# Priming the expert-output staging semaphores with an initial credit and shifting their waits

A Trainium2 kernel in raw Bass, reviewed for correctness before it was run.

## The reference

~~~python
import math
import jax, jax.numpy as jnp
from jax import lax
import numpy as np
D_MODEL = 1024
BATCH = 1
SEQ = 128
DEPTH = 1
DEC_BATCH = 1
DEC_SEQ = 512
PAST_LEN = 128
GRID_W = 64
N_HEADS = 4
D_QK = 64
D_V = 128
ATTN_W = N_HEADS * D_V
CONV_W = D_MODEL - ATTN_W
CONV_K = 3
IN_W = 3 * ATTN_W + 3 * CONV_W
N_GROUPS = 4
EXP_PER_GROUP = 4
N_EXPERTS = N_GROUPS * EXP_PER_GROUP
TOP_K = 2
D_EXPERT = 512
ROPE_BASE = 10000.0
Q_BLOCK = 128
EPS = 1e-6
kernel_name = "hymba_diffattn_shortconv_hiermoe_dit_step"
def rmsnorm(x, g):
    xf = x.astype(jnp.float32)
    y = xf * lax.rsqrt(jnp.mean(xf * xf, axis=-1, keepdims=True) + EPS)
    return (y * g.astype(jnp.float32)).astype(x.dtype)
def adaln(cond, w_mod, b_mod):
    m = jnp.einsum('nd,de->ne', jax.nn.silu(cond), w_mod) + b_mod
    return jnp.split(m[:, None, :], 6, axis=-1)
def axial_rope_tables(L):
    n_rows = L // GRID_W
    row = jnp.repeat(jnp.arange(n_rows), GRID_W).astype(jnp.float32)
    col = jnp.tile(jnp.arange(GRID_W), n_rows).astype(jnp.float32)
    nf = D_QK // 4
    inv = ROPE_BASE ** (-jnp.arange(nf, dtype=jnp.float32) / nf)
    ar = row[:, None] * inv
    ac = col[:, None] * inv
    ang = jnp.concatenate([ar, ar, ac, ac], axis=-1)
    return jnp.cos(ang), jnp.sin(ang)
def apply_axial_rope(x, cos, sin):
    x4 = x.reshape(x.shape[:-1] + (2, 2, D_QK // 4))
    rot = jnp.stack([-x4[..., 1, :], x4[..., 0, :]], axis=-2).reshape(x.shape)
    c = cos[:, None, :]
    s = sin[:, None, :]
    return (x.astype(jnp.float32) * c + rot.astype(jnp.float32) * s).astype(x.dtype)
def diff_attention(q, k, v, lam):
    B, H, Lq, _ = q.shape
    nb = Lq // Q_BLOCK
    scale = 1.0 / math.sqrt(D_QK)
    qb = q.reshape(B, H, nb, Q_BLOCK, 2 * D_QK).transpose(2, 0, 1, 3, 4)
    k1, k2 = k[..., :D_QK], k[..., D_QK:]
    def block(qi):
        s1 = jnp.einsum('bhqd,bhkd->bhqk', qi[..., :D_QK], k1).astype(jnp.float32) * scale
        s2 = jnp.einsum('bhqd,bhkd->bhqk', qi[..., D_QK:], k2).astype(jnp.float32) * scale
        p = jax.nn.softmax(s1, axis=-1) - lam * jax.nn.softmax(s2, axis=-1)
        return jnp.einsum('bhqk,bhkd->bhqd', p.astype(v.dtype), v)
    o = lax.map(block, qb)
    return o.transpose(1, 2, 0, 3, 4).reshape(B, H, Lq, D_V)
def short_conv(u, w):
    return lax.conv_general_dilated(
        u, w[:, None, :].astype(u.dtype), window_strides=(1,), padding=((1, 1),),
        dimension_numbers=('NWC', 'WIO', 'NWC'), feature_group_count=u.shape[-1])
def token_mixer(h, p, lam, lam_init, rope, ctx_kv):
    B, L, _ = h.shape
    z = jnp.einsum('bld,de->ble', h, p['w_in'])
    q, k, v, gb, gc, u = jnp.split(
        z, [ATTN_W, 2 * ATTN_W, 3 * ATTN_W, 3 * ATTN_W + CONV_W, 3 * ATTN_W + 2 * CONV_W], axis=-1)
    q = q.reshape(B, L, N_HEADS, 2, D_QK).transpose(0, 2, 1, 3, 4)
    k = k.reshape(B, L, N_HEADS, 2, D_QK).transpose(0, 2, 1, 3, 4)
    v = v.reshape(B, L, N_HEADS, D_V).transpose(0, 2, 1, 3)
    if rope is not None:
        q = apply_axial_rope(q, rope[0], rope[1])
        k = apply_axial_rope(k, rope[0], rope[1])
    q = q.reshape(B, N_HEADS, L, 2 * D_QK)
    k = k.reshape(B, N_HEADS, L, 2 * D_QK)
    if ctx_kv is not None:
        k_all = jnp.concatenate([ctx_kv[0].astype(k.dtype), k], axis=2)
        v_all = jnp.concatenate([ctx_kv[1].astype(v.dtype), v], axis=2)
    else:
        k_all, v_all = k, v
    o = diff_attention(q, k_all, v_all, lam)
    o = rmsnorm(o, p['subln_g']) * (1.0 - lam_init)
    o = o.transpose(0, 2, 1, 3).reshape(B, L, ATTN_W)
    y_conv = gb * short_conv(gc * u, p['conv_w'])
    out = jnp.einsum('ble,ed->bld', jnp.concatenate([o, y_conv], axis=-1), p['w_o'])
    return out, k, v
def hier_moe(h, p):
    B, L, D = h.shape
    t = h.reshape(B * L, D)
    pg = jax.nn.softmax(jnp.einsum('td,dg->tg', t, p['w_rg']).astype(jnp.float32), axis=-1)
    g_sel = jnp.argmax(pg, axis=-1)
    p_sel = jnp.max(pg, axis=-1, keepdims=True)
    le = jnp.einsum('td,de->te', t, p['w_re']).astype(jnp.float32).reshape(-1, N_GROUPS, EXP_PER_GROUP)
    le_sel = jnp.einsum('tg,tge->te', jax.nn.one_hot(g_sel, N_GROUPS, dtype=jnp.float32), le)
    wt, idx = lax.top_k(jax.nn.softmax(le_sel, axis=-1), TOP_K)
    wt = wt / jnp.sum(wt, axis=-1, keepdims=True) * p_sel
    eidx = g_sel[:, None] * EXP_PER_GROUP + idx
    gate = jnp.sum(jax.nn.one_hot(eidx, N_EXPERTS, dtype=jnp.float32) * wt[..., None], axis=1)
    y = jnp.zeros((B * L, D), jnp.float32)
    for e in range(N_EXPERTS):
        a = jax.nn.silu(t @ p['w_eg'][e]) * (t @ p['w_eu'][e])
        y = y + gate[:, e:e + 1] * (a @ p['w_ed'][e]).astype(jnp.float32)
    return y.astype(h.dtype).reshape(B, L, D)
def layer(x, mod, p, lam, lam_init, rope, ctx_kv):
    shift1, scale1, gate1, shift2, scale2, gate2 = mod
    h = rmsnorm(x, p['g_pre1']) * (1 + scale1) + shift1
    out, k, v = token_mixer(h, p, lam, lam_init, rope, ctx_kv)
    x = x + gate1 * rmsnorm(out, p['g_post1'])
    h = rmsnorm(x, p['g_pre2']) * (1 + scale2) + shift2
    x = x + gate2 * rmsnorm(hier_moe(h, p), p['g_post2'])
    return x, k, v
def setup_inputs(seed: int = 0) -> dict:
    key = jax.random.key(seed)
    ks = jax.random.split(key, 26)
    def nrm(k, shape, s):
        return jax.random.normal(k, shape, jnp.float32) * s
    D = D_MODEL
    return {
        "x_prompt": nrm(ks[0], (BATCH, SEQ, D), 1.0),
        "x_sample": nrm(ks[1], (DEC_BATCH, DEC_SEQ, D), 1.0),
        "cache_k": nrm(ks[2], (DEC_BATCH, DEPTH, N_HEADS, PAST_LEN, 2 * D_QK), 1.0),
        "cache_v": nrm(ks[3], (DEC_BATCH, DEPTH, N_HEADS, PAST_LEN, D_V), 1.0),
        "c": nrm(ks[4], (DEC_BATCH, D), 1.0),
        "c_ctx": nrm(ks[5], (D,), 1.0),
        "w_mod": nrm(ks[6], (DEPTH, D, 6 * D), 0.5 * D ** -0.5),
        "b_mod": nrm(ks[7], (DEPTH, 6 * D), 0.02),
        "g_pre1": 1.0 + nrm(ks[8], (DEPTH, D), 0.02),
        "g_post1": 1.0 + nrm(ks[9], (DEPTH, D), 0.02),
        "g_pre2": 1.0 + nrm(ks[10], (DEPTH, D), 0.02),
        "g_post2": 1.0 + nrm(ks[11], (DEPTH, D), 0.02),
        "w_in": nrm(ks[12], (DEPTH, D, IN_W), D ** -0.5),
        "conv_w": nrm(ks[13], (DEPTH, CONV_K, CONV_W), CONV_K ** -0.5),
        "lambda_q1": nrm(ks[14], (DEPTH, D_QK), 0.1),
        "lambda_k1": nrm(ks[15], (DEPTH, D_QK), 0.1),
        "lambda_q2": nrm(ks[16], (DEPTH, D_QK), 0.1),
        "lambda_k2": nrm(ks[17], (DEPTH, D_QK), 0.1),
        "subln_g": 1.0 + nrm(ks[18], (DEPTH, D_V), 0.02),
        "w_o": nrm(ks[19], (DEPTH, D, D), D ** -0.5),
        "w_router_group": nrm(ks[20], (DEPTH, D, N_GROUPS), D ** -0.5),
        "w_router_expert": nrm(ks[21], (DEPTH, D, N_EXPERTS), D ** -0.5),
        "w_exp_gate": nrm(ks[22], (DEPTH, N_EXPERTS, D, D_EXPERT), D ** -0.5),
        "w_exp_up": nrm(ks[23], (DEPTH, N_EXPERTS, D, D_EXPERT), D ** -0.5),
        "w_exp_down": nrm(ks[24], (DEPTH, N_EXPERTS, D_EXPERT, D), D_EXPERT ** -0.5),
    }
def reference(x_prompt, x_sample, cache_k, cache_v, c, c_ctx, w_mod, b_mod,
              g_pre1, g_post1, g_pre2, g_post2, w_in, conv_w,
              lambda_q1, lambda_k1, lambda_q2, lambda_k2, subln_g, w_o,
              w_router_group, w_router_expert, w_exp_gate, w_exp_up, w_exp_down):
    rope = axial_rope_tables(x_sample.shape[1])
    xp = x_prompt
    xs = x_sample
    new_k = []
    new_v = []
    for l in range(DEPTH):
        lam_init = 0.8 - 0.6 * math.exp(-0.3 * l)
        lam = (jnp.exp(jnp.sum(lambda_q1[l].astype(jnp.float32) * lambda_k1[l].astype(jnp.float32)))
               - jnp.exp(jnp.sum(lambda_q2[l].astype(jnp.float32) * lambda_k2[l].astype(jnp.float32)))
               + lam_init)
        p = {
            'w_in': w_in[l], 'w_o': w_o[l], 'conv_w': conv_w[l], 'subln_g': subln_g[l],
            'g_pre1': g_pre1[l], 'g_post1': g_post1[l], 'g_pre2': g_pre2[l], 'g_post2': g_post2[l],
            'w_rg': w_router_group[l], 'w_re': w_router_expert[l],
            'w_eg': w_exp_gate[l], 'w_eu': w_exp_up[l], 'w_ed': w_exp_down[l],
        }
        mod_ctx = adaln(c_ctx[None, :], w_mod[l], b_mod[l])
        mod_lat = adaln(c, w_mod[l], b_mod[l])
        xp, kp, vp = layer(xp, mod_ctx, p, lam, lam_init, None, None)
        new_k.append(kp)
        new_v.append(vp)
        xs, _, _ = layer(xs, mod_lat, p, lam, lam_init, rope, (cache_k[:, l], cache_v[:, l]))
    new_cache_k = jnp.stack(new_k, axis=1)
    new_cache_v = jnp.stack(new_v, axis=1)
    return (xp, xs, new_cache_k, new_cache_v)
_drawn_inputs = setup_inputs
def setup_inputs(seed=0):
    import zlib
    import numpy as np
    out = dict(_drawn_inputs(seed))
    spreads = {}
    factors = {'g_post2': 23.811, 'lambda_q1': 10.934}
    for name, (base, spread) in spreads.items():
        noise = np.random.default_rng([zlib.crc32(name.encode()), seed]).standard_normal(out[name].shape)
        drawn = base * np.exp(spread * noise) if base else spread * noise
        out[name] = __import__('jax').numpy.asarray(drawn.astype(out[name].dtype))
    for name, factor in factors.items():
        out[name] = (out[name] * factor).astype(out[name].dtype)
    return out
~~~

## The kernel before

This version passed the check below.

Parts that the change does not touch are left out, as marked.

~~~python
import math
from contextlib import ExitStack
import concourse.bass as bass
from concourse import mybir
F32 = mybir.dt.float32
I32 = mybir.dt.int32
U32 = mybir.dt.uint32
ALU = mybir.AluOpType
ACT = mybir.ActivationFunctionType
AX = mybir.AxisListType.X
P = 128
D = 1024
KC = D // P
L_LAT, L_CTX, L_PAST = 512, 128, 128
TB = (L_LAT + L_CTX) // P
CTX = TB - 1
TOK = TB * P
H, DV, DQ = 4, 128, 64
KEYS = L_PAST + L_LAT
N = 512
NEXP, GROUPS, EPG, FE = 16, 4, 4, 512
EPS = 1e-6
SCALE = 1.0 / math.sqrt(DQ)
LAM_INIT = 0.8 - 0.6 * math.exp(-0.3 * 0)
BIG = 1e30
SLOTS_RING = 6
N_MOD, N_IN, N_O = 6 * D // N, 6, 2
MOD_EARLY = 4
N_PRE = N_MOD + N_IN + N_O
MAX_TILES = NEXP + (2 * TOK - 1) // P
MAX_PAIRS = (MAX_TILES + 1) // 2
XS_TILES = 2 * MAX_PAIRS + 1
def build(nc, a):
# ... lines 34 to 39 left out
    mod_d = nc.dram_tensor("mod_rows", [2, 6 * D], F32).ap()
    xs_d = nc.dram_tensor("expert_rows", [XS_TILES * P, D], F32).ap()
    os_d = xs_d
    ctx = ExitStack()
    with ctx:
        def sb(name, shape, dt=F32):
            return ctx.enter_context(nc.sbuf_tensor(name, shape, dt))
        def sem(name):
            return ctx.enter_context(nc.semaphore(name))
# ... lines 49 to 63 left out
        ps = ctx.enter_context(nc.psum_tensor("ps", [P, 8, N], F32))
# ... lines 65 to 71 left out
        V = qkv[:, 5632:5632 + 6 * N].rearrange("p (b n) -> p b n", b=6)
        bc = qkv[:, 0:8 * D].rearrange("p (v c d) -> p v c d", v=4, c=2)
        def col(i, n=1):
            return small[:, i:i + n]
        condc = col(0, 16).rearrange("p (k c) -> p k c", c=2)
        condr = col(16, 16).rearrange("p (c k) -> p c k", c=2)
        gpre1 = col(32, 8)
        A1 = col(40, 16).rearrange("p (c k) -> p c k", c=2)
        B1 = col(56, 16).rearrange("p (c k) -> p c k", c=2)
        convw = col(72, 12).rearrange("p (t c) -> p t c", t=3)
        ssq, rt, rstd = col(84, 5), col(89, 5), col(94, 5)
        subg = col(99)
        nlam = col(100)
        epsc = col(101)
        lamw = col(102, 4)
        gate = col(106, 10).rearrange("p (j b) -> p j b", j=2)
        mx = col(116, 4).rearrange("p (u c) -> p u c", c=2)
        nm = col(120, 4).rearrange("p (u c) -> p u c", c=2)
        sm = col(124, 4).rearrange("p (u c) -> p u c", c=2)
        rc = col(128, 4).rearrange("p (u c) -> p u c", c=2)
        nr2 = col(132, 2)
        ss2, rt2, rs2 = col(134, 5), col(139, 5), col(144, 5)
        ss3, rt3, rs3 = col(149, 5), col(154, 5), col(159, 5)
        ss4, rt4, rs4 = col(164, 5), col(169, 5), col(174, 5)
        logit = sb("logits", [P, TB, GROUPS + NEXP])
        lamv = hT_mem[:, 0:4 * DQ].rearrange("p (v d) -> p v d", v=4)
        lamp = hT_mem[:, 4 * DQ:6 * DQ].rearrange("p (v d) -> p v d", v=2)
        loaded = [sem(f"panel_loaded{i}") for i in range(SLOTS_RING)]
        S = {n: sem(n) for n in (
# ... lines 101 to 107 left out
            "oh_ready cum_mm slots steer_ready zero_src zeroed scattered "
            "xs_in0 xs_in1 xs_tr xT_act xT_dve g_mm u_mm sil act_a a_tr aT_ev dn_mm o_act o_dve os_out0 os_out1 "
            "gath0 gath1 ysq yrt yout y_dma dve_chain act_chain pool_chain").split()}
        pre = ([("mod", c) for c in range(MOD_EARLY)] + [("in", c) for c in range(N_IN)]
# ... lines 112 to 124 left out
        MODST = {}
# ... lines 126 to 130 left out
        UNITS = [(h, b) for h in range(H) for b in range(TB)]
# ... lines 132 to 148 left out
        CU = work[:, 640:640 + TOK + 4]
        CUl, CUc = CU[:, 0:L_LAT + 2], CU[:, L_LAT + 2:TOK + 4]
        rw = {}
        at = [0]
        def rwork(name, n):
            rw[name] = work[:, 1024 + at[0]:1024 + at[0] + n]
            at[0] += n
        for name, n in (("gm", 5), ("eq", 20), ("oh", 20), ("dg", 20), ("eg", 20), ("sg", 5), ("ps", 5), ("E", 80),
                        ("o1", 80), ("o2", 80), ("m1", 5), ("m2", 5), ("d2", 5), ("e2", 5), ("t80", 80), ("f", 5),
                        ("A", 80), ("R", 80), ("nt", 16), ("st", 16), ("b2", 16), ("r", 5), ("bA", 5), ("bB", 5),
                        ("tt", 16), ("cmp", 160), ("tile", 16), ("np", 1), ("io8", 16), ("e128", 16)):
            rwork(name, n)
        assert at[0] <= 1024
        def yg(b, j):
            return ring[:, b, j * D:(j + 1) * D]
        block = ctx.enter_context(nc.Block())
        @block.sync
        def _(sp):
            def wait_used(n):
                kind, c = pre[n]
                if kind == "mod":
                    sp.wait_ge(S["mod_mm"], c + 1)
                elif kind == "o":
                    sp.wait_ge(S["wo_mm"], TB)
                elif c < 3:
                    sp.wait_ge(S["z_mm"], TB * (c + 1))
                else:
                    sp.wait_ge(S["conv_mm"], 12)
            sp.dma_start(x[:, 0:4, :], a["x_sample"].rearrange("b (t p) d -> p (b t) d", p=P)).then_inc(S["x_lat_in"], 16)
            sp.dma_start(x[:, CTX, :], a["x_prompt"][0, :, :]).then_inc(S["x_ctx_in"], 16)
            for n, (kind, c) in enumerate(pre):
                src = {"mod": w_mod, "in": w_in, "o": w_o}[kind]
                if n >= SLOTS_RING:
                    wait_used(n - SLOTS_RING)
                sp.dma_start(panel(n), src[:, :, c * N:(c + 1) * N]).then_inc(loaded[n % SLOTS_RING], 16)
            def expert_panels(p, e, i=None):
                for j, src in enumerate((w_eg, w_eu, w_ed)):
                    n = moe_panel(p, j)
                    s = n % SLOTS_RING
                    if i is None:
                        wait_used(n - SLOTS_RING)
                    else:
                        sp.wait_ge(S[("g_mm", "u_mm", "dn_mm")[j]], 2 * i + p + 1)
                    out = ring[:, s, :].rearrange("p (k n) -> p k n", k=KC if j < 2 else 4)
                    if i is None:
                        sp.dma_start(out, src[e, :, :, :]).then_inc(loaded[s], 16)
                    else:
                        sp.dma_start(out, src[bass.ds(e, 1), :, :, :].rearrange("a p k n -> p (a k) n")).then_inc(loaded[s], 16)
            expert_panels(0, 0)
            expert_panels(1, 1)
            sp.wait_ge(S["scattered"], 16 * 2 * TB)
            sp.dma_start(xtile[0], xs_d[0:P, :]).then_inc(S["xs_in0"], 16)
            sp.dma_start(xtile[1], xs_d[P:2 * P, :]).then_inc(S["xs_in1"], 16)
            sp.wait_ge(S["steer_ready"], 1)
            later = sp.value_load(steer[0:1, 30:31], min_val=NEXP // 2 - 1, max_val=MAX_PAIRS - 1)
            with sp.Fori(0, later) as i:
                for p in range(2):
                    sp.wait_ge(S["xs_tr"], 2 * i + p + 1)
                    sp.dma_start(xtile[p], xs_d[bass.ds(2 * P * i + (2 + p) * P, P), :]).then_inc(S[f"xs_in{p}"], 16)
                    e = sp.value_load(steer[0:1, bass.ds(2 * i + p + 2, 1)], min_val=0, max_val=NEXP - 1)
                    expert_panels(p, e, i)
            sp.wait_ge(S["xs_tr"], 2 * later + 1)
            sp.dma_start(xtile[0], xs_d[bass.ds(2 * P * later + 2 * P, P), :]).then_inc(S["xs_in0"], 16)
        @block.gpsimd
        def _(pool):
            pool.memset(ident[:, :], 0.0).then_inc(S["pool_chain"], 1)
            pool.memset(tri[:, :], 1.0).then_inc(S["pool_chain"], 1)
            pool.memset(ones[:, :], 1.0).then_inc(S["consts"], 1)
            pool.memset(epsc, EPS).then_inc(S["consts"], 1)
            pool.wait_ge(S["pool_chain"], 2)
            pool.affine_select(out=ident[:, :], in_=ident[:, :], compare_op=ALU.not_equal, fill=1.0, base=0,
                               pattern=[[-1, P]], channel_multiplier=1).then_inc(S["consts"], 1)
            pool.affine_select(out=tri[:, :], in_=tri[:, :], compare_op=ALU.is_gt, fill=0.0, base=0,
                               pattern=[[1, P]], channel_multiplier=-1).then_inc(S["consts"], 1)
            pool.iota(iota[:, 0:16], pattern=[[1, 16]], base=0, channel_multiplier=0,
                      allow_small_or_imprecise_dtypes=True).then_inc(S["consts"], 1)
            pool.wait_ge(S["wo_mm"], 1)
            pool.memset(zero_rows, 0.0).then_inc(S["zero_src"], 1)
            pool.wait_ge(S["zero_src"], 1)
            for t in range(XS_TILES):
                for j in range(2):
                    pool.dma_start(xs_d[t * P:(t + 1) * P, j * 512:(j + 1) * 512], zero_rows).then_inc(S["zeroed"], 16)
            pool.wait_ge(S["zeroed"], 32 * XS_TILES)
            pool.wait_ge(S["slots"], 1)
            for b in range(TB):
                for j in range(2):
                    pool.indirect_dma_start(out=xs_d[:, :], out_offset=bass.IndirectOffsetOnAxis(ap=idx[:, j, b:b + 1], axis=0),
                                            in_=h2[:, b, :], in_offset=None).then_inc(S["scattered"], 16)
            pool.wait_ge(S["steer_ready"], 1)
            pairs = pool.value_load(steer[0:1, 31:32], min_val=NEXP // 2, max_val=MAX_PAIRS)
            pool.wait_ge(S["os_out0"], 16 * pairs)
            pool.wait_ge(S["os_out1"], 16 * pairs)
            pool.tensor_tensor(col(180), epsc, epsc, ALU.add).then_inc(S["pool_chain"], 1)
            pool.wait_ge(S["pool_chain"], 3)
            for b in range(TB):
                for j in range(2):
                    pool.indirect_dma_start(out=yg(b, j), out_offset=None, in_=os_d[:, :],
                                            in_offset=bass.IndirectOffsetOnAxis(ap=idx[:, j, b:b + 1], axis=0)
                                            ).then_inc(gathered[b], 16)
        @block.scalar
        def _(act):
            n_chain = [0]
            def link(ins):
                n_chain[0] += 1
                ins.then_inc(S["act_chain"], 1)
                act.wait_ge(S["act_chain"], n_chain[0])
            with nc.allow_non_contiguous_dma(reason="vectors of the model dimension as columns"):
                act.dma_start(condr[:, 0, :], a["c"].rearrange("b (k p) -> p (b k)", p=P)).then_inc(S["cond_in"], 16)
                act.dma_start(condr[:, 1, :], a["c_ctx"].rearrange("(k p) -> p k", p=P)).then_inc(S["cond_in"], 16)
                def stage_mod(c):
                    brow, grow, _ = mod_mem(c)
                    act.dma_start(brow, a["b_mod"][:, c * N:(c + 1) * N].broadcast_to([2, N])).then_inc(S[f"modst{c % 2}"], 16)
                    if c in norm_of:
                        act.dma_start(grow, a[norm_of[c]][:, (c % 2) * N:(c % 2 + 1) * N].broadcast_to([2, N])).then_inc(S[f"modst{c % 2}"], 16)
                stage_mod(0)
                stage_mod(1)
                act.dma_start(gpre1, a["g_pre1"].rearrange("l (k p) -> p (l k)", p=P)).then_inc(S["gpre_in"], 16)
                for t in range(3):
                    act.dma_start(convw[:, t, :], a["conv_w"][0, t, :].rearrange("(c p) -> p c", p=P)).then_inc(S["convw_in"], 16)
                act.dma_start(subg, a["subln_g"].rearrange("l p -> p l")).then_inc(S["subg_in"], 16)
                for v, n in enumerate(("lambda_q1", "lambda_k1", "lambda_q2", "lambda_k2")):
                    act.dma_start(lamv[:, v, :], a[n].broadcast_to([P, DQ])).then_inc(S["lam_in"], 16)
                for t in range(2):
                    act.dma_start(rope[:, :, t, :], a["rope"][t, :, :].rearrange("(t p) d -> p t d", p=P)).then_inc(S["rope_in"], 16)
                act.dma_start(wr[:, :, 0:GROUPS], a["w_router_group"].rearrange("l (k p) n -> p (l k) n", p=P)).then_inc(S["wr_in"], 16)
                act.dma_start(wr[:, :, GROUPS:], a["w_router_expert"].rearrange("l (k p) n -> p (l k) n", p=P)).then_inc(S["wr_in"], 16)
                act.dma_start(ck, a["cache_k"].rearrange("b l h p d -> p (b l h) d")).then_inc(S["ck_in"], 16)
            act.wait_ge(S["cond_in"], 32)
            nc.scalar.activation(condc.rearrange("p k c -> p c k"), condr, ACT.Silu).then_inc(S["silu_done"], 1)
            act.wait_ge(S["x_lat_in"], 16)
            act.wait_ge(S["x_ctx_in"], 16)
            act.wait_ge(S["consts"], 5)
            for b in range(TB):
                ins = nc.scalar.activation(xn[:, b, :], x[:, b, :], ACT.Square, accum_out=ssq[:, b:b + 1])
            link(ins)
            nc.scalar.activation(rt, ssq, ACT.Sqrt, bias=epsc, scale=1.0 / D).then_inc(S["rms1"], 1)
            act.wait_ge(S["lam_prod"], 1)
            nc.scalar.activation(lamw[:, 2:4], lamw[:, 0:2], ACT.Exp).then_inc(S["lam_exp"], 1)
            for c in range(2, MOD_EARLY):
                act.wait_ge(S["mod_row"], c - 1)
                if c - 2 < MOD_EARLY:
                    act.wait_ge(S["col_mm"], c - 1)
                stage_mod(c)
            act.wait_ge(S["a1_ready"], 1)
            for k in range(KC):
                act.wait_ge(S["h_tr"], k + 1)
                nc.scalar.activation(hT[:, k, 0:L_LAT], ps[:, 2 * (k % 2), :], ACT.Identity,
                                     bias=B1[:, 0, k:k + 1], scale=A1[:, 0, k:k + 1]).then_inc(S["hT_lat"], 1)
            act.wait_ge(S["h_tr"], KC)
            act.dma_start(V[:, 0, :].rearrange("p (h d) -> p h d", h=H), a["cache_v"].rearrange("b l h p d -> p (b l h) d")).then_inc(S["cv_in"], 16)
            def qk_out(g):
                part, b = g // TB, g % TB
                act.wait_ge(S["qk_tr"], g + 1)
                dst = qT[:, :, b * P:(b + 1) * P] if part == 0 else kT[:, :, (b + 1) * P:(b + 2) * P]
                nc.scalar.copy(dst, ps[:, 2 + g % 2, :].rearrange("p (h t) -> p h t", h=H)).then_inc(S["qkT"], 1)
            for g in range(2 * TB):
                qk_out(g)
            for b in range(TB):
                act.wait_ge(S["z_mm"], 2 * TB + b + 1)
                nc.scalar.copy(V[:, b + 1, :], ps[:, (2 * TB + b) % 2, :]).then_inc(S["v_done"], 1)
# ... lines 309 to 332 left out
                                         accum_out=sm[:, u % 2, c:c + 1]).then_inc(S[f"exp{c}"], 1)
            def pt_out(u):
                act.wait_ge(S["p_tr"], u + 1)
                if u >= 2:
                    act.wait_ge(S["pv_mm"], u - 1)
                nk = N if UNITS[u][1] < CTX else L_CTX
                nc.scalar.copy(pt_buf(u)[:, 0:nk], ps[:, 4, 0:nk]).then_inc(S["pt_act"], 1)
            def o_out(u):
                h, b = UNITS[u]
                act.wait_ge(S["pv_mm"], u + 1)
                nc.scalar.copy(catT[:, h, b * P:(b + 1) * P], ps[:, 6 + u % 2, 0:P]).then_inc(S["o_evac"], 1)
            for u in range(len(UNITS) + 2):
                if u < len(UNITS):
                    exps(u)
                if 1 <= u <= len(UNITS):
                    pt_out(u - 1)
                if u >= 2:
                    o_out(u - 2)
            stage_mod(4)
            stage_mod(5)
            for h in range(H):
                act.wait_ge(S["osq_mm"], h + 1)
                nc.scalar.activation(hT_mem[:, 3840:3840 + TOK], psf[:, 1024 * (h % 2):1024 * (h % 2) + TOK],
                                     ACT.Sqrt, bias=epsc, scale=1.0 / DV).then_inc(S["osr"], 1)
                if h < H - 1:
                    act.wait_ge(S["onorm"], h + 1)
            def send_mod(c):
                act.wait_ge(S["mod_row"], c + 1)
                act.dma_start(mod_d[:, c * N:(c + 1) * N], mod_mem(c)[2]).then_inc(S[f"modout{c % 2}"], 16)
            for c in range(MOD_EARLY, N_MOD):
                send_mod(c)
                if c + 2 < N_MOD:
                    stage_mod(c + 2)
            act.wait_ge(S["modout0"], 16 * (N_MOD - MOD_EARLY) // 2)
            act.wait_ge(S["modout1"], 16 * (N_MOD - MOD_EARLY) // 2)
            for v, off in enumerate((2 * D, 3 * D, 4 * D, 5 * D)):
                for c in range(2):
                    act.dma_start(bc[:, v, c, :], mod_d[c:c + 1, off:off + D].broadcast_to([P, D])).then_inc(S[f"bc{2 * v + c}"], 16)
            for b in range(TB):
                act.wait_ge(S["wo_mm"], b + 1)
                if b == 0:
                    act.wait_ge(S["modout0"], 16 * (N_MOD - MOD_EARLY) // 2)
                link(nc.scalar.activation(h2[:, b, :], psf[:, 1024 * (b % 2):1024 * (b % 2) + D], ACT.Square, accum_out=ss2[:, b:b + 1]))
                nc.scalar.activation(rt2[:, b:b + 1], ss2[:, b:b + 1], ACT.Sqrt, bias=epsc, scale=1.0 / D).then_inc(S["rt2s"], 1)
                act.wait_ge(S["x2s"], b + 1)
                link(nc.scalar.activation(h2[:, b, :], x[:, b, :], ACT.Square, accum_out=ss3[:, b:b + 1]))
                nc.scalar.activation(rt3[:, b:b + 1], ss3[:, b:b + 1], ACT.Sqrt, bias=epsc, scale=1.0 / D).then_inc(S["rt3s"], 1)
                act.wait_ge(S["h2_tr"], b + 1)
                if b >= 1:
                    act.wait_ge(S["lg_mm"], b)
                nc.scalar.copy(work[:, 0:1024], psf[:, 2048:3072]).then_inc(S["h2T_ev"], 1)
            act.wait_ge(S["oh_ready"], 1)
            nc.scalar.activation(rw["eg"], rw["dg"], ACT.Exp).then_inc(S["exp0"], 1)
            nc.scalar.activation(rw["e2"], rw["d2"], ACT.Exp).then_inc(S["exp0"], 1)
            act.wait_ge(S["steer_ready"], 1)
            act.wait_ge(S["scattered"], 16 * 2 * TB)
            act.wait_ge(S["xs_tr"], 1)
            nc.scalar.copy(xT.rearrange("p k t -> p (k t)")[:, 0:512], ps[:, 2, :]).then_inc(S["xT_act"], 1)
            pairs = act.value_load(steer[0:1, 31:32], min_val=NEXP // 2, max_val=MAX_PAIRS)
            with act.Fori(0, pairs) as i:
                for p in range(2):
                    act.wait_ge(S["g_mm"], 2 * i + p + 1)
                    nc.scalar.activation(sil, ps[:, 0, :], ACT.Silu).then_inc(S["sil"], 1)
                    act.wait_ge(S["xs_tr"], 2 * i + p + 2)
                    nc.scalar.copy(xT.rearrange("p k t -> p (k t)")[:, 0:512], ps[:, 2, :]).then_inc(S["xT_act"], 1)
                    act.wait_ge(S["a_tr"], 2 * i + p + 1)
                    nc.scalar.copy(aT.rearrange("p k t -> p (k t)"), ps[:, 4, :]).then_inc(S["aT_ev"], 1)
                    act.wait_ge(S["dn_mm"], 2 * i + p + 1)
                    act.wait_ge(S[f"os_out{p}"], 16 * i)
                    nc.scalar.copy(ostage[p][:, 0:N], ps[:, 5, :]).then_inc(S["o_act"], 1)
                    act.wait_ge(S["o_act"], 2 * i + p + 1)
                    act.wait_ge(S["o_dve"], 2 * i + p + 1)
                    act.dma_start(os_d[bass.ds(2 * P * i + p * P, P), :], ostage[p]).then_inc(S[f"os_out{p}"], 16)
            for b in range(TB):
                act.wait_ge(S["ysq"], b + 1)
                link(nc.scalar.activation(yg(b, 1), yg(b, 0), ACT.Square, accum_out=ss4[:, b:b + 1]))
                nc.scalar.activation(rt4[:, b:b + 1], ss4[:, b:b + 1], ACT.Sqrt, bias=epsc, scale=1.0 / D).then_inc(S["yrt"], 1)
            for b in range(TB):
                act.wait_ge(S["yout"], b + 1)
                dst = a["out_lat"][0, b * P:(b + 1) * P, :] if b < CTX else a["out_ctx"][0, :, :]
                act.dma_start(dst, yg(b, 1)).then_inc(S["y_dma"], 16)
            act.wait_ge(S["y_dma"], 16 * TB)
            act.wait_ge(S["cache_out"], 32)
        @block.vector
        def _(dve):
            n_chain = [0]
            def link(ins):
                n_chain[0] += 1
                ins.then_inc(S["dve_chain"], 1)
                dve.wait_ge(S["dve_chain"], n_chain[0])
            tt, ts, stt = nc.vector.tensor_tensor, nc.vector.tensor_scalar, nc.vector.scalar_tensor_tensor
            dve.wait_ge(S["lam_in"], 64)
            link(tt(lamp, lamv[:, 0:4:2, :], lamv[:, 1:4:2, :], ALU.mult))
            nc.vector.reduce_sum(lamw[:, 0:2], lamp, axis=AX).then_inc(S["lam_prod"], 1)
            dve.wait_ge(S["rms1"], 1)
            link(nc.vector.reciprocal(rstd, rt))
            for b in range(TB):
                ts(xn[:, b, :], x[:, b, :], rstd[:, b:b + 1], None, ALU.mult).then_inc(S["xn_ready"], 1)
            dve.wait_ge(S["lam_exp"], 1)
            link(tt(nlam, lamw[:, 3:4], lamw[:, 2:3], ALU.subtract))
            link(ts(nlam, nlam, -LAM_INIT, None, ALU.add))
            def mod_row(c):
                brow, grow, row = mod_mem(c)
                dve.wait_ge(S["mod_mm"], c + 1)
                dve.wait_ge(S[f"modst{c % 2}"], MODST[c])
                if 2 <= c < MOD_EARLY:
                    dve.wait_ge(S["col_mm"], c - 1)
                if c >= MOD_EARLY + 2:
                    dve.wait_ge(S[f"modout{c % 2}"], 16 * ((c - MOD_EARLY) // 2))
                src = ps[0:2, 4 + c % 2, :]
                if c in norm_of:
                    link(tt(row, src, brow, ALU.add))
                    one = 1.0 if c in (8, 9) else 0.0
                    stt(row, row, one, grow, ALU.add, ALU.mult).then_inc(S["mod_row"], 1)
                else:
                    tt(row, src, brow, ALU.add).then_inc(S["mod_row"], 1)
            for c in range(MOD_EARLY):
                mod_row(c)
            dve.wait_ge(S["gpre_in"], 16)
            dve.wait_ge(S["col_mm"], MOD_EARLY)
            cols = ps[:, 6, 0:32].rearrange("p (s k c) -> p s c k", s=2, c=2)
            link(nc.vector.tensor_copy(B1, cols[:, 0, :, :]))
            link(stt(A1[:, 0, :], cols[:, 1, 0, :], 1.0, gpre1, ALU.add, ALU.mult))
            stt(A1[:, 1, :], cols[:, 1, 1, :], 1.0, gpre1, ALU.add, ALU.mult).then_inc(S["a1_ready"], 1)
            dve.wait_ge(S["a1_ready"], 1)
            for k in range(KC):
                dve.wait_ge(S["h_tr"], k + 1)
                ts(hT[:, k, L_LAT:TOK], ps[:, 2 * (k % 2) + 1, 0:P], A1[:, 1, k:k + 1], B1[:, 1, k:k + 1],
                   ALU.mult, ALU.add).then_inc(S["hT_ctx"], 1)
            dve.wait_ge(S["rope_in"], 32)
            for g in range(2 * TB):
                b = g % TB
                src = ps[:, g % 2, :]
                dve.wait_ge(S["z_mm"], g + 1)
                if g >= 2:
                    dve.wait_ge(S["qk_tr"], g - 1)
                if b == CTX:
# ... lines 470 to 582 left out
            first_max(v3("oh"), G, rw["gm"], GROUPS)
            link(tt(v3("dg"), G, bcast(rw["gm"], GROUPS), ALU.subtract))
            oh4 = rw["oh"].rearrange("p (b g o) -> p b g o", b=TB, o=1).broadcast_to([P, TB, GROUPS, EPG])
            v4 = lambda ap: ap.rearrange("p b (g e) -> p b g e", g=GROUPS)
            link(tt(v4(v3("E")), v4(E16), oh4, ALU.mult))
            link(ts(v4(v3("t80")), oh4, -1.0, BIG, ALU.add, ALU.mult))
            link(tt(v3("E"), v3("E"), v3("t80"), ALU.add))
            first_max(v3("o1"), v3("E"), rw["m1"], NEXP)
            link(stt(v3("E"), v3("o1"), -4 * BIG, v3("E"), ALU.mult, ALU.add))
            first_max(v3("o2"), v3("E"), rw["m2"], NEXP)
            link(tt(v3("A"), v3("o1"), v3("o2"), ALU.add))
            tt(rw["d2"], rw["m2"], rw["m1"], ALU.subtract).then_inc(S["oh_ready"], 1)
            dve.wait_ge(S["exp0"], len(UNITS) + 2)
            link(nc.vector.reduce_sum(rw["sg"], v3("eg"), axis=AX))
            link(nc.vector.reciprocal(rw["ps"], rw["sg"]))
            link(ts(rw["m1"], rw["e2"], 1.0, None, ALU.add))
            link(nc.vector.reciprocal(rw["m2"], rw["m1"]))
            link(tt(gate[:, 0, :], rw["m2"], rw["ps"], ALU.mult))
            link(tt(gate[:, 1, :], gate[:, 0, :], rw["e2"], ALU.mult))
            dve.wait_ge(S["cum_mm"], 1)
            link(nc.vector.tensor_copy(v3("R"), ps[:, 7, 0:TB * 16].rearrange("p (b n) -> p b n", b=TB)))
            cntp = ps[:, 7, 80:96]
            link(ts(rw["nt"], cntp, float(P), None, ALU.is_gt))
            for j in range(2, 5):
                link(stt(rw["nt"], cntp, float(P * j), rw["nt"], ALU.is_gt, ALU.add))
            link(nc.vector.tensor_tensor_scan(rw["st"], ones[:, 0:16], rw["nt"], 0.0, ALU.mult, ALU.add))
            link(tt(rw["b2"], rw["st"], rw["nt"], ALU.subtract))
            link(ts(rw["b2"], rw["b2"], float(NEXP - 1), float(P), ALU.add, ALU.mult))
            for j, o in enumerate(("o1", "o2")):
                for out, w in (("r", v3("R")), ("bA", rw["e128"].rearrange("p (o n) -> p o n", o=1).broadcast_to([P, TB, 16])),
                               ("bB", rw["b2"].rearrange("p (o n) -> p o n", o=1).broadcast_to([P, TB, 16]))):
                    link(tt(v3("t80"), v3(o), w, ALU.mult))
                    link(nc.vector.reduce_sum(rw[out], v3("t80"), axis=AX))
                link(tt(rw["bB"], rw["bB"], rw["bA"], ALU.subtract))
                link(stt(rw["bB"], rw["r"], float(P), rw["bB"], ALU.is_ge, ALU.mult))
                link(tt(rw["bA"], rw["bA"], rw["bB"], ALU.add))
                link(tt(rw["r"], rw["r"], rw["bA"], ALU.add))
                link(nc.vector.tensor_copy(idx[:, j, :], rw["r"]))
            dve.wait_ge(S["h2s"], TB)
            nc.vector.tensor_copy(rw["np"], rw["gm"][:, 0:1]).then_inc(S["slots"], 1)
            cmp = rw["cmp"][0:1, :].rearrange("p (t e) -> p t e", t=10)
            link(tt(cmp, rw["st"][0:1, :].rearrange("p (o e) -> p o e", o=1).broadcast_to([1, 10, 16]),
                    iota[0:1, 0:10].rearrange("p (t o) -> p t o", o=1).broadcast_to([1, 10, 16]), ALU.is_le))
            link(nc.vector.reduce_sum(rw["tt"][0:1, 0:10], cmp, axis=AX))
            link(ts(rw["tt"][0:1, 0:10], rw["tt"][0:1, 0:10], float(NEXP - 1), None, ALU.min))
            link(nc.vector.memset(steer[:, :], 0))
            link(nc.vector.tensor_copy(steer[0:1, 16:26], rw["tt"][0:1, 0:10]))
            link(nc.vector.tensor_copy(steer[0:1, 0:16], iota[0:1, 0:16]))
            link(ts(rw["tile"][0:1, 0:5], iota[0:1, 0:5], 2.0, None, ALU.mult))
            link(tt(rw["tile"][0:1, 8:13], rw["st"][0:1, 15:16].broadcast_to([1, 5]), rw["tile"][0:1, 0:5], ALU.is_gt))
            link(nc.vector.reduce_sum(rw["np"][0:1, :], rw["tile"][0:1, 8:13], axis=AX))
            link(ts(rw["np"][0:1, :], rw["np"][0:1, :], float(NEXP // 2), None, ALU.add))
            link(nc.vector.tensor_copy(steer[0:1, 31:32], rw["np"][0:1, :]))
            link(ts(steer[0:1, 30:31], rw["np"][0:1, :], -1.0, None, ALU.add))
            nc.vector.tensor_copy(rw["np"], rw["gm"][:, 0:1]).then_inc(S["steer_ready"], 1)
            dve.wait_ge(S["steer_ready"], 1)
            dve.wait_ge(S["scattered"], 16 * 2 * TB)
            dve.wait_ge(S["xs_tr"], 1)
            nc.vector.tensor_copy(xT.rearrange("p k t -> p (k t)")[:, 512:1024], ps[:, 3, :]).then_inc(S["xT_dve"], 1)
            pairs = dve.value_load(steer[0:1, 31:32], min_val=NEXP // 2, max_val=MAX_PAIRS)
            with dve.Fori(0, pairs) as i:
                for p in range(2):
                    dve.wait_ge(S["sil"], 2 * i + p + 1)
                    dve.wait_ge(S["u_mm"], 2 * i + p + 1)
                    tt(act_rows, ps[:, 1, :], sil, ALU.mult).then_inc(S["act_a"], 1)
                    dve.wait_ge(S["xs_tr"], 2 * i + p + 2)
                    nc.vector.tensor_copy(xT.rearrange("p k t -> p (k t)")[:, 512:1024], ps[:, 3, :]).then_inc(S["xT_dve"], 1)
                    dve.wait_ge(S["dn_mm"], 2 * i + p + 1)
                    dve.wait_ge(S[f"os_out{p}"], 16 * i)
                    nc.vector.tensor_copy(ostage[p][:, N:D], ps[:, 6, :]).then_inc(S["o_dve"], 1)
            for b in range(TB):
                dve.wait_ge(gathered[b], 32)
                link(ts(yg(b, 1), yg(b, 1), gate[:, 1, b:b + 1], None, ALU.mult))
                stt(yg(b, 0), yg(b, 0), gate[:, 0, b:b + 1], yg(b, 1), ALU.mult, ALU.add).then_inc(S["ysq"], 1)
            for b in range(TB):
                c = 1 if b == CTX else 0
                dve.wait_ge(S["yrt"], b + 1)
                link(nc.vector.reciprocal(rs4[:, b:b + 1], rt4[:, b:b + 1]))
                link(stt(yg(b, 0), yg(b, 0), rs4[:, b:b + 1], bc[:, 3, c, :], ALU.mult, ALU.mult))
                tt(yg(b, 1), yg(b, 0), x[:, b, :], ALU.add).then_inc(S["yout"], 1)
        @block.tensor
        def _(pe):
            mm = nc.tensor.matmul
            def mod(c):
                n = place["mod", c]
                panel_ready(pe, n)
                if c >= 2:
                    pe.wait_ge(S["mod_row"], c - 1)
                for k in range(KC):
                    ins = mm(ps[0:2, 4 + c % 2, :], condc[:, k, :], panel(n)[:, k, :], start=(k == 0), stop=(k == KC - 1))
                ins.then_inc(S["mod_mm"], 1)
            def mod_cols(c):
                pe.wait_ge(S["mod_row"], c + 1)
                for j in range(4):
                    o = (4 * c + j) * 2
                    ins = mm(ps[:, 6, o:o + 2], mod_mem(c)[2][:, j * P:(j + 1) * P], ident[0:2, 0:2], start=True, stop=True)
                ins.then_inc(S["col_mm"], 1)
            pe.wait_ge(S["consts"], 5)
            pe.wait_ge(S["silu_done"], 1)
            mod(0)
            for c in range(1, MOD_EARLY):
                mod(c)
                mod_cols(c - 1)
            mod_cols(MOD_EARLY - 1)
            pe.wait_ge(S["xn_ready"], TB)
            for k in range(KC):
                if k >= 2:
                    pe.wait_ge(S["hT_lat"], k - 1)
                    pe.wait_ge(S["hT_ctx"], k - 1)
                for b in range(4):
                    nc.tensor.transpose(ps[:, 2 * (k % 2), b * P:(b + 1) * P], xn[:, b, k * P:(k + 1) * P], ident[:, :])
                nc.tensor.transpose(ps[:, 2 * (k % 2) + 1, 0:P], xn[:, CTX, k * P:(k + 1) * P], ident[:, :]).then_inc(S["h_tr"], 1)
            pe.wait_ge(S["hT_lat"], KC)
            pe.wait_ge(S["hT_ctx"], KC)
            def transpose_rows(g):
                pe.wait_ge(S["roped"], g + 1)
                if g >= 2:
                    pe.wait_ge(S["qkT"], g - 1)
                for h in range(H):
                    ins = nc.tensor.transpose(ps[:, 2 + g % 2, h * P:(h + 1) * P], qr(g)[:, h * P:(h + 1) * P], ident[:, :])
                ins.then_inc(S["qk_tr"], 1)
            for g in range(3 * TB):
                part, b = g // TB, g % TB
                n = place["in", part]
                if b == 0:
                    panel_ready(pe, n)
                if 2 <= g < 2 * TB + 2:
                    pe.wait_ge(S["roped"], g - 1)
                elif g >= 2:
                    pe.wait_ge(S["v_done"], g - 2 * TB - 1)
                for k in range(KC):
                    ins = mm(ps[:, g % 2, :], hT[:, k, b * P:(b + 1) * P], panel(n)[:, k, :], start=(k == 0), stop=(k == KC - 1))
                ins.then_inc(S["z_mm"], 1)
                if 1 <= g <= 2 * TB:
                    transpose_rows(g - 1)
            pe.wait_ge(S["ck_in"], 16)
            for h in range(H):
# ... lines 720 to 825 left out
            A = rw["A"].rearrange("p (b n) -> p b n", b=TB)
# ... lines 827 to 839 left out
            x_transposes(0)
            pairs = pe.value_load(steer[0:1, 31:32], min_val=NEXP // 2, max_val=MAX_PAIRS)
            with pe.Fori(0, pairs) as i:
                for p in range(2):
                    t = 2 * i + p
# ... lines 845 to 870 left out
_INS = ["x_prompt", "x_sample", "cache_k", "cache_v", "c", "c_ctx", "w_mod", "b_mod", "g_pre1", "g_post1", "g_pre2",
        "g_post2", "w_in", "conv_w", "lambda_q1", "lambda_k1", "lambda_q2", "lambda_k2", "subln_g", "w_o",
        "w_router_group", "w_router_expert", "w_exp_gate", "w_exp_up", "w_exp_down"]
_OUTS = [("out_ctx", (1, 128, 1024)), ("out_lat", (1, 512, 1024)),
# ... lines 875 to 884 left out
def kernel(**inputs):
# ... lines 886 to 890 left out
    for name in _INS:
        v = np.ascontiguousarray(inputs[name])
        arrays[f"in_{name}"] = v
        aps[name] = nc.dram_tensor(f"in_{name}", v.shape, mybir.dt.from_np(v.dtype), kind="ExternalInput").ap()
    arrays["rope"] = rope_tables()
    aps["rope"] = nc.dram_tensor("rope", arrays["rope"].shape, F32, kind="ExternalInput").ap()
    for name, shape in _OUTS:
        aps[name] = nc.dram_tensor(name, shape, F32, kind="ExternalOutput").ap()
# ... lines 899 to 902 left out
~~~

## The change

The expert loop stages each output tile in `ostage[p]` and stores it by DMA, with `os_out0` and `os_out1` telling ScalarE, VectorE and GpSimd when a staging buffer is free or all stores have landed. The change gives each semaphore one credit of 16 at kernel start, from two small GpSimd memsets. Every wait is raised by 16, so the first trip waits for a positive value like all later ones. The protocol and the data movement otherwise stay as they were.

~~~diff
--- before.py
+++ after.py
@@ -214,8 +214,10 @@
             pool.memset(ident[:, :], 0.0).then_inc(S["pool_chain"], 1)
             pool.memset(tri[:, :], 1.0).then_inc(S["pool_chain"], 1)
             pool.memset(ones[:, :], 1.0).then_inc(S["consts"], 1)
             pool.memset(epsc, EPS).then_inc(S["consts"], 1)
+            pool.memset(col(181), 0.0).then_inc(S["os_out0"], 16)
+            pool.memset(col(182), 0.0).then_inc(S["os_out1"], 16)
             pool.wait_ge(S["pool_chain"], 2)
             pool.affine_select(out=ident[:, :], in_=ident[:, :], compare_op=ALU.not_equal, fill=1.0, base=0,
                                pattern=[[-1, P]], channel_multiplier=1).then_inc(S["consts"], 1)
             pool.affine_select(out=tri[:, :], in_=tri[:, :], compare_op=ALU.is_gt, fill=0.0, base=0,
@@ -235,10 +237,10 @@
                     pool.indirect_dma_start(out=xs_d[:, :], out_offset=bass.IndirectOffsetOnAxis(ap=idx[:, j, b:b + 1], axis=0),
                                             in_=h2[:, b, :], in_offset=None).then_inc(S["scattered"], 16)
             pool.wait_ge(S["steer_ready"], 1)
             pairs = pool.value_load(steer[0:1, 31:32], min_val=NEXP // 2, max_val=MAX_PAIRS)
-            pool.wait_ge(S["os_out0"], 16 * pairs)
-            pool.wait_ge(S["os_out1"], 16 * pairs)
+            pool.wait_ge(S["os_out0"], 16 * pairs + 16)
+            pool.wait_ge(S["os_out1"], 16 * pairs + 16)
             pool.tensor_tensor(col(180), epsc, epsc, ALU.add).then_inc(S["pool_chain"], 1)
             pool.wait_ge(S["pool_chain"], 3)
             for b in range(TB):
                 for j in range(2):
@@ -397,9 +399,9 @@
                     nc.scalar.copy(xT.rearrange("p k t -> p (k t)")[:, 0:512], ps[:, 2, :]).then_inc(S["xT_act"], 1)
                     act.wait_ge(S["a_tr"], 2 * i + p + 1)
                     nc.scalar.copy(aT.rearrange("p k t -> p (k t)"), ps[:, 4, :]).then_inc(S["aT_ev"], 1)
                     act.wait_ge(S["dn_mm"], 2 * i + p + 1)
-                    act.wait_ge(S[f"os_out{p}"], 16 * i)
+                    act.wait_ge(S[f"os_out{p}"], 16 * i + 16)
                     nc.scalar.copy(ostage[p][:, 0:N], ps[:, 5, :]).then_inc(S["o_act"], 1)
                     act.wait_ge(S["o_act"], 2 * i + p + 1)
                     act.wait_ge(S["o_dve"], 2 * i + p + 1)
                     act.dma_start(os_d[bass.ds(2 * P * i + p * P, P), :], ostage[p]).then_inc(S[f"os_out{p}"], 16)
@@ -647,9 +649,9 @@
                     tt(act_rows, ps[:, 1, :], sil, ALU.mult).then_inc(S["act_a"], 1)
                     dve.wait_ge(S["xs_tr"], 2 * i + p + 2)
                     nc.vector.tensor_copy(xT.rearrange("p k t -> p (k t)")[:, 512:1024], ps[:, 3, :]).then_inc(S["xT_dve"], 1)
                     dve.wait_ge(S["dn_mm"], 2 * i + p + 1)
-                    dve.wait_ge(S[f"os_out{p}"], 16 * i)
+                    dve.wait_ge(S[f"os_out{p}"], 16 * i + 16)
                     nc.vector.tensor_copy(ostage[p][:, N:D], ps[:, 6, :]).then_inc(S["o_dve"], 1)
             for b in range(TB):
                 dve.wait_ge(gathered[b], 32)
                 link(ts(yg(b, 1), yg(b, 1), gate[:, 1, b:b + 1], None, ALU.mult))
~~~

## The check

The check is the build for the chip, then a run in the instruction-level simulator with its race detector on. The run must end, and the outputs must be finite and agree with the reference within bounds. The ways it can end:

A. it passes
B. a data race: two accesses to the same memory (SBUF, PSUM or DRAM) that nothing orders, a PSUM bank conflict among them
C. a semaphore race: a wait that different increments can meet, or an increment or clear that is not ordered with a wait and can change what the wait sees
D. deadlock or hang: instructions wait on each other for ever, whether the build finds the cycle, the simulator stops, or the run times out
E. NaN or inf turns up in an output or on the way
F. wrong values: finite, but they differ from the reference by more than the check allows
G. a read of memory that was never written or still holds another tile's data, or an access out of bounds
H. the build refuses the kernel: no space, an operand or instruction that the hardware rules do not allow, or a check of the builder such as low-precision accumulation
I. the chip stops the program with an error

## The review, before the run

**Scope.** Two Pool memsets are new, on `col(181)` and `col(182)`, adding 16 to `os_out0` and `os_out1`. The waits on those semaphores rise by 16 in three places: two on Pool, and one each in the ACT and DVE loops. No other visible wait names `os_out`. SP waits on `xs_tr`, `g_mm`, `u_mm` and `dn_mm` instead. The left-out PE lines are said to be untouched. A leftover unshifted wait there would be 16 too weak.

**Counts, per parity p.**
- Trip 0: ACT and DVE wait for 16, which the memset supplies.
- ACT then issues the store with `.then_inc(S[f"os_out{p}"], 16)`, and the value becomes 32.
- Trip 1 waits for 32, which is the memset plus store 0. Trip i waits for 16·i+16, which is the memset plus i stores.
- After the loop the value is 16 + 16·pairs, exactly Pool's `16 * pairs + 16`. `MAX_PAIRS` is (25+1)//2 = 13, so the peak is 224. `zeroed` already reaches 32·27 = 864.

**Can a wait be met by the wrong increment?** Store i is issued only after ACT itself passed 16·i+16 and after `act.wait_ge(S["o_dve"], 2 * i + p + 1)`. DVE makes that `o_dve` increment only after its own `os_out` wait. Store i therefore cannot satisfy either trip-i wait. The Pool credit precedes the first store because ACT must see 16 first, so the two increment sources are ordered. At most one store per semaphore is in flight, so partial DMA increments cannot stand in for another store.

**Staging reuse.** ACT writes columns 0..511 of `ostage[p]` and DVE writes 512..1023, each behind the shifted wait. Trip 1 still needs store 0 complete, so the write-after-read protection is the same as before.

**Gather.** Pool waits for all stores on both parities before the indirect loads from `os_d`. With `+ 16` the credit cannot hide a missing last store. Without it the gather would start one store early.

**Deadlock.** The memsets sit early in Pool's stream, before its first wait, `pool.wait_ge(S["pool_chain"], 2)`. They depend on nothing. They do not touch `pool_chain` or `consts`, so the thresholds 2, 3 and 5 there still hold.

**Memory.** The visible map of `small` ends at `rs4 = col(174)` with five columns, then the dummy `col(180)`. Columns 181 and 182 overlap no visible user, and nothing reads them. The declared width of `small` is in the left-out lines. It must be at least 183, while the earlier code proves only 181.

**Expressions.** `16 * i + 16` and `16 * pairs + 16` have the same form as the accepted `2 * i + p + 1` and `2 * later + 1`.

**Numerics and PSUM.** No operand, bank or data instruction changes.

**Least trusted place.** This is `pool.memset(col(181), 0.0).then_inc(S["os_out0"], 16)`. It is a compute instruction adding 16 to a semaphore that DMAs also use. The Trainium skill's opening guidance page gives compute increments as 1. Its page "DMA: Bandwidth & Descriptors" advises a dedicated semaphore that is zero at first DMA use.

Here the value at first DMA use is 16. Arithmetically that is harmless, since waits remain multiples of 16 and the DMA only adds. The remaining risk is a builder rule against the increment size or against mixing the two kinds of source. No visible line shows such a check. No visible compute instruction in the old code uses a step above 1, so the point is not proved. The ordering proof holds regardless, which leaves a refusal by the build as the main alternative.

Chances: A 78%, B 2%, C 5%, D 2%, E 1%, F 1%, G 2%, H 8%, I 1%.

Forecast: A

## The result

The version passed the check.

## Which parts matter

Each of these was run through the same check:

- the change without its part at lines 218 to 218 (from `pool.wait_ge(S["pool_chain"], 2)`) of the kernel before: deadlocked ("DeadlockException: Deadlock detected! / simulate(): machine quiescent with 15 timeline(s) still parked — deadlock: /   core 0 I-1862: parked on SemWait { wait: SyncWait { sync_type: semaphore, id: 199, ant_name: Some("os_out0"), wait_mode: sem_ge_reg, wait_value: None, wait_reg: Some("DVE_tmp_1859") }, receive_overhead_ns: 7 }")
- the change without its part at lines 239 to 240 (from `pool.wait_ge(S["os_out0"], 16 * pairs)`) of the kernel before: failed with a data race ("RaceCondition: Single-core race (core 0) / WRITE(weight_ring) without proper synchronization with prior op WRITE(weight_ring) that updates panel_loaded0 to 192, but this WRITE only waited on panel_loaded0 >= 176. Both are SDMA packets (numbered per (queue, engine) ring, over the whole run, in the order their producers registered them): prior is packets on HWDGE queue of SP (qSPDynamicHW) engines 0,1,2,3,4,5,6,7,8,9,10,11,12,13,14,15 (#84 on engine 0); current is packets on SWDGE queue 0 (qPoolDynamic) engines 0,1,2,3,4,5,6,7,8,9,10,11,12,13,14,15 (#64 on")
- the change without its part at lines 401 to 401 (from `act.wait_ge(S[f"os_out{p}"], 16 * i)`) of the kernel before: failed with a data race ("RaceCondition: Single-core race (core 0) / WRITE(catT_mem) without proper synchronization with prior op READ(catT_mem) that updates os_out0 to 32, but this WRITE only waited on os_out0 >= 16. The prior op is SDMA packets on HWDGE queue of Activation (qActDynamicHW) engines 0,1,2,3,4,5,6,7,8,9,10,11,12,13,14,15 (#53 on engine 0). / Prior Instruction I-817 : ACT DMACopy out=[dt.float32@expert_rows_set:R[Activation_tmp_815][[1024, 128], [1, 1024]], R64[Activation_bcreg1_lo:Activation_bcreg1_hi]] in=[dt.float32@catT_mem_set+2048:[[5120, 128], [1, 1024]], R64")

## Why

The change shifts one semaphore protocol by a constant. It holds because the credit and every visible wait moved together. Three of its four parts were each removed, and each removal failed.

**The credit.** The two memsets, the first being `pool.memset(col(181), 0.0).then_inc(S["os_out0"], 16)`, stand before Pool's first wait, so they depend on nothing. In code order, DVE's trip 0 stops at its shifted `os_out0` wait, ahead of its write of `ostage[0]`. ACT's body has the same wait ahead of its copy, and its store comes after that. The store is the only other visible increment of `os_out0`, and it also needs `act.wait_ge(S["o_dve"], 2 * i + p + 1)`. Without the memsets the value is 0 and the store that would raise it lies behind waits for 16. That run deadlocked, with DVE printed as parked on `os_out0`.

**Staging reuse on ACT.** After the credit and store 0 the semaphore holds 32. Trip 1 waits for 16·1+16 = 32, so ACT's copy follows the DMA's read of `ostage[0]`. With the old `16 * i`, trip 1 would need only 16, which the credit alone gives. The run without this part reported exactly those numbers: a write of `catT_mem` against a read "that updates os_out0 to 32", while the write "only waited on os_out0 >= 16".

**Staging reuse on DVE.** The same arithmetic applies to columns `N:D`, which DVE writes. Leaving only this wait unshifted was not run. By count it has the same gap, unless left-out lines order it otherwise.

**The gather.** After the loop each semaphore holds 16 + 16·pairs, which is Pool's `16 * pairs + 16`. With the old threshold Pool proceeds one store short on each parity. The tool reported this on the weight ring, not on `os_d`. `yg(b, j)` is a slice of `ring`, and the gather overwrote a slot whose load raised `panel_loaded0` to 192 while the gather was ordered only after 176.

These numbers fit the last pair. Twenty early panels put n = 0, 6, 12 and 18 in slot 0. If each pair then loads one panel there, 192/16 = 12 = 4 + 8 gives eight pairs. The 176 is then the panel of the seventh pair, the last one whose store the old threshold still covers. `moe_panel` is not printed, so the one-per-pair step is an inference.

**No mistaken increments.** ACT issues store i only after passing its own 16·i+16 wait and after DVE has passed its own. At most one store per semaphore is therefore in flight, and the credit always precedes the first store. The check raised no semaphore race.

**Build and memory.** The build accepted a compute instruction that adds 16, and the two new columns of `small`. Nothing visible reads those columns.

**Not settled.** Removing either Pool line or either memset alone was not run. Whether a different number of pairs behaves the same was also not run, though the counts hold for any value of `pairs`.

## On a chip

A simulator pass does not show that a chip accepts this mix of sources: the Trainium skill's opening page gives compute increments as 1, and its page "DMA: Bandwidth & Descriptors" says that the semaphore must be 0 at first DMA use, while here it is 16. The waits stay at multiples of 16 with one store in flight per semaphore, so the counting is consistent in the code, but the kernel departs from both stated rules and no chip run is shown.

## The review in hindsight

The forecast was right. The deciding step was to count the value per trip ("the value becomes 32", "Trip 1 waits for 32") and to show that store i cannot meet a trip-i wait, since both ACT and DVE must pass first. The run without ACT's part printed the same 32 and 16.

The main doubt, a build refusal of a compute step of 16, was fairly held open, and the pass closed it for the build and the simulator.

One real gap is in the gather paragraph. It names the loads from `os_d` as what Pool's waits guard, does not mention where they write, and says the gather would otherwise "start one store early". The same waits also order the gather's destination: `return ring[:, b, j * D:(j + 1) * D]` shows that `yg` reuses the weight ring. With the threshold one store short, that reuse is where the tool reported the race. The line is printed, so the second duty of the wait could have been listed.

## What to carry to other kernels

When a semaphore is given a starting credit, every threshold on it must rise by the same amount if its wait is to cover the same increments as before. For a semaphore that DMAs also raise, the chip rules quoted above (0 at first DMA use, compute steps of 1) speak against such a credit, and a simulator pass does not lift them. Here a missing credit deadlocked, and a wait left at the old threshold let a buffer be reused one DMA too early. For each shifted wait, list everything it orders, the destination of the next operation as well as its source, because the final wait here also protected the weight ring. Count the value at trips 0 and 1 and at loop exit, and check that no later increment can be issued before the wait that it could satisfy.
